# A change to a kernel

A Trainium2 kernel in raw Bass. Each change is traced through the code before it is run; then its result is given, and at the end why.

## The inputs

From the reference program:

~~~python
D_MODEL = 1024
BATCH = 1
SEQ = 512
DEPTH = 2
EPS = 1e-6
NEG = -1e30
FORCE = 1e4
GDN_DK = 128
GDN_DV = 128
GDN_HEADS = (D_MODEL // 2) // GDN_DV
GDN_QK = GDN_HEADS * GDN_DK
GDN_V = GDN_HEADS * GDN_DV
GDN_CONV = 4
GDN_CHUNK = 64
NSA_DH = 64
NSA_HEADS = (D_MODEL // 2) // NSA_DH
NSA_GROUPS = 2
NSA_Q = NSA_HEADS * NSA_DH
NSA_KV = NSA_GROUPS * NSA_DH
CMP_LEN = 32
CMP_STRIDE = 16
CMP_HIDDEN = 2 * NSA_DH
SLC_LEN = 64
SLC_TOPK = 8
WINDOW = 512
Q_BLOCK = 128
GLA_HEADS = 4
GLA_DK = (D_MODEL // 2) // GLA_HEADS
GLA_DV = D_MODEL // GLA_HEADS
GLA_QK = GLA_HEADS * GLA_DK
GLA_V = GLA_HEADS * GLA_DV
GLA_RANK = 16
GLA_TAU = 16.0
GLA_CHUNK = 64
D_FF = ((8 * D_MODEL // 3 + 127) // 128) * 128
FFN_CONV = 3
EVEN_SPLITS = (2 * GDN_QK + GDN_V, GDN_HEADS, GDN_HEADS, GDN_V, NSA_Q, 6 * NSA_KV, 3 * NSA_HEADS)
EVEN_IN = 2 * GDN_QK + GDN_V + 2 * GDN_HEADS + GDN_V + NSA_Q + 6 * NSA_KV + 3 * NSA_HEADS
EVEN_OUT = GDN_V + NSA_Q
_drawn_inputs = setup_inputs
def setup_inputs(seed: int = 0) -> dict:
    key = jax.random.key(seed)
    ks = jax.random.split(key, 24)
    NE = (DEPTH + 1) // 2
    NO = DEPTH // 2
    f32 = jnp.float32
    def dense(k, shape, fan_in):
        return jax.random.normal(k, shape, f32) * (fan_in ** -0.5)
    def gain(k, shape):
        return 1.0 + 0.05 * jax.random.normal(k, shape, f32)
    def small(k, shape, s=0.02):
        return s * jax.random.normal(k, shape, f32)
    dt = jnp.exp(jax.random.uniform(ks[10], (NE, GDN_HEADS), f32, math.log(1e-3), math.log(1e-1)))
    return {
        "x": jax.random.normal(ks[0], (BATCH, SEQ, D_MODEL), f32),
        "norm_gains": gain(ks[1], (DEPTH, 4, D_MODEL)),
        "ffn_w_in": dense(ks[2], (DEPTH, D_MODEL, 2 * D_FF), D_MODEL),
        "ffn_conv_w": dense(ks[3], (DEPTH, FFN_CONV, 2 * D_FF), FFN_CONV),
        "ffn_conv_b": small(ks[4], (DEPTH, 2 * D_FF)),
        "ffn_w_out": dense(ks[5], (DEPTH, D_FF, D_MODEL), D_FF),
        "hyb_w_in": dense(ks[6], (NE, D_MODEL, EVEN_IN), D_MODEL),
        "hyb_w_out": dense(ks[7], (NE, EVEN_OUT, D_MODEL), EVEN_OUT),
        "gdn_conv_w": dense(ks[8], (NE, GDN_CONV, 2 * GDN_QK + GDN_V), GDN_CONV),
        "gdn_A_log": jnp.log(jax.random.uniform(ks[9], (NE, GDN_HEADS), f32, 1.0, 16.0)),
        "gdn_dt_bias": dt + jnp.log(-jnp.expm1(-dt)),
        "gdn_o_norm": gain(ks[11], (NE, GDN_DV)),
        "nsa_cmp_pe": small(ks[12], (NE, 2, CMP_LEN, NSA_DH)),
        "nsa_cmp_w1": dense(ks[13], (NE, 2, CMP_LEN * NSA_DH, CMP_HIDDEN), CMP_LEN * NSA_DH),
        "nsa_cmp_b1": small(ks[14], (NE, 2, CMP_HIDDEN)),
        "nsa_cmp_w2": dense(ks[15], (NE, 2, CMP_HIDDEN, NSA_DH), CMP_HIDDEN),
        "gla_w_in": dense(ks[16], (NO, D_MODEL, ODD_IN), D_MODEL),
        "gla_a_w2": dense(ks[17], (NO, GLA_RANK, GLA_QK), GLA_RANK),
        "gla_a_b": small(ks[18], (NO, GLA_QK), 0.1),
        "gla_o_norm": gain(ks[19], (NO, GLA_DV)),
        "gla_w_out": dense(ks[20], (NO, GLA_V, D_MODEL), GLA_V),
    }
def setup_inputs(seed=0):
    import zlib
    import numpy as np
    out = dict(_drawn_inputs(seed))
    spreads = {}
    factors = {'nsa_cmp_pe': 4.612, 'nsa_cmp_b1': 4.79}
    for name, (base, spread) in spreads.items():
        noise = np.random.default_rng([zlib.crc32(name.encode()), seed]).standard_normal(out[name].shape)
        drawn = base * np.exp(spread * noise) if base else spread * noise
        out[name] = __import__('jax').numpy.asarray(drawn.astype(out[name].dtype))
    for name, factor in factors.items():
        out[name] = (out[name] * factor).astype(out[name].dtype)
    return out
~~~

## The kernel

This version passes the check below. Parts that the changes do not touch are left out, as marked.

~~~python
from contextlib import ExitStack
import concourse.bass as bass
from concourse import mybir
F32 = mybir.dt.float32
F16 = mybir.dt.float16
ALU = mybir.AluOpType
ACT = mybir.ActivationFunctionType
AX_X = mybir.AxisListType.X
P = 128
D = 1024
S = 512
DB = D // P
NT = S // P
# ... lines 14 to 16 left out
SLOTS = 4
H = 4
GC = 4
NH = 8
# ... lines 21 to 28 left out
HIN, OUTB, FIN, GIN = 27, DB, 2 * FB, 25
C_HIN, O_HIN = 0, 0
# ... lines 31 to 45 left out
ROWS, QKV, QB, KC, VC, KSW, VSW, GA = 0, 1, 13, 17, 18, 19, 21, 23
ALR, GQ, GK, GV, GR = 0, 1, 5, 9, 17
PARAM = {}
# ... lines 49 to 61 left out
def build(nc, out_x, in_x, in_par, in_msk, in_w, in_fo, in_w1, in_w2, in_aw2):
    with ExitStack() as ctx:
# ... lines 64 to 67 left out
        bank = [ctx.enter_context(nc.psum_tensor(f"bank{i}", [P, S], F32)) for i in range(8)]
        x = sb("x", [P, DB, S])
        hh = sb("hh", [P, DB, S], F16)
        hl = sb("hl", [P, DB, S], F16)
# ... lines 72 to 80 left out
        hf = sb("hf", [P, 2, S])
        rln = sb("rln", [P, S])
        rstd = sb("rstd", [P, S])
        epsc = sb("epsc", [P, 4])
        onec = sb("onec", [P, 1])
# ... lines 86 to 89 left out
        def pr(name, i=0, n=1):
            a = PARAM[name][0] + i
            return par[:, a:a + n]
        def mk(name):
            return msk[:, MASKS[name][0]:MASKS[name][1]]
        ident = mk("ident")
        ones = sb("ones", [P, P])[:, :]
        zero = sb("zero", [1, S], F16)
        def view(at, *dims):
            n = 1
            for d in dims:
                n *= d
            assert at + n <= ARENA, (at, n)
            v = arena[:, at:at + n]
            if len(dims) == 1:
                return v
            if len(dims) == 2:
                return v.rearrange("p (a b) -> p a b", b=dims[1])
            return v.rearrange("p (a b c) -> p a b c", b=dims[1], c=dims[2])
# ... lines 109 to 114 left out
        QKVS = view(0, 12, S)
        AK = view(6144, H, NT, P)
        AQ = view(8192, H, NT, P)
        TT = view(10240, H, NT, P)
        UU = view(12288, H, NT, P)
        XX = view(14336, H, NT, P)
        BM = view(16384, H, NT, P)
        KD = view(18432, H, NT, P)
        EE = view(20480, 3, S)
# ... lines 124 to 126 left out
        VTP = view(27136, 2 * S).bitcast(F16).rearrange("p (l b n c) -> p l b n c", l=2, b=2, c=P)
        VBD = view(28160, 2, 4 * DH)
        KCM = view(28672, NCP).bitcast(F16).rearrange("p (l c) -> p l c", l=2)
# ... lines 130 to 136 stand in the diff
        KCF = view(8448, 2, S)
        VF = view(20992, 2, S)
        W1 = view(10496, 2 * CL // 8, 8 * P)
# ... lines 140 to 151 left out
        GT, BT, GLB, EGT, BEG, EKD, EGL = (small[:, 16 * i:16 * i + 16] for i in range(7))
        NMX = small[:, 112:114]
        LS = small[:, 128:144]
        RC = small[:, 144:152]
        CMX, CLS, CRC = small[:, 160:192], small[:, 192:224], small[:, 224:256]
        NA = small[:, 256:257]
# ... lines 158 to 178 left out
        s_msk = sem("masks_loaded")
# ... lines 180 to 205 left out
        v_link = sem("vector_step")
        a_link = sem("scalar_step")
# ... lines 208 to 240 left out
        vl, al, gl_ = [0], [0], [0]
        PASSES = ((0, 0), (0, 1), (1, 0))
        def link(eng, ins, signal, at):
            ins.then_inc(signal, 1)
            at[0] += 1
            eng.wait_ge(signal, at[0])
        def tiles(a):
            return a.rearrange("p (n c) -> p n c", c=P)
# ... lines 249 to 261 left out
        def split_hi(act, c, it=0, n=0):
            if c >= C_END:
                return
            act.wait_ge(w_dma[c % SLOTS], it * (n // SLOTS * 16) + 16 * (c // SLOTS + 1))
            if c >= SLOTS:
                act.wait_ge(w_used, it * n + (c - SLOTS + 1))
            k = kb_of(c) * P
            act.activation(whi[:, c % SLOTS, 0:k], raw[:, c % SLOTS, 0:k], ACT.Copy, scale=WS).then_inc(w_hi, 1)
# ... lines 270 to 276 left out
        def chunk(pe, c, o, mh, ml, k0=0, first=True, last=True, it=0, n=0):
            pe.wait_ge(w_lo, it * n + (c + 1))
            if first and o >= SLOTS:
                no = n if kb_of(c) == DB and n != 12 else 4
                pe.wait_ge(b_free[o % SLOTS], it * (no // SLOTS) + o // SLOTS)
            s, nk = c % SLOTS, kb_of(c)
            for k in range(nk):
                wh, wl = whi[:, s, k * P:(k + 1) * P], wlo[:, s, k * P:(k + 1) * P]
                pe.matmul(bank[o % SLOTS][:, :], wh, mh[:, k0 + k, :], start=(first and k == 0), stop=False)
                pe.matmul(bank[o % SLOTS][:, :], wh, ml[:, k0 + k, :], start=False, stop=False)
                m = pe.matmul(bank[o % SLOTS][:, :], wl, mh[:, k0 + k, :], start=False, stop=(last and k == nk - 1))
            m.then_inc(w_used, 1)
# ... lines 289 to 303 left out
        def project(pe, c, o, count, e):
            first_two(pe, c, o, s_h, DB * (e // 2))
            peel = 2 + (count - 2) % SLOTS
            for i in range(2, peel):
                chunk(pe, c + i, o + i, hh, hl)
            with pe.Fori(0, (count - peel) // SLOTS) as it:
                for j in range(SLOTS):
                    chunk(pe, c + peel + j, o + peel + j, hh, hl, it=it, n=SLOTS)
# ... lines 312 to 320 left out
        def was_read(eng, o, it=0, n=0):
            eng.wait_ge(b_free[o % SLOTS], it * (n // SLOTS) + (o // SLOTS + 1))
# ... lines 323 to 332 left out
        def act_rstd(act, e):
            act.preload_act_table_set("natural_log_exp_and_others")
            act.wait_ge(s_sum, e + 1)
            act.activation(rln[:, :], bank[4][:, :], ACT.Ln, bias=epsc[:, 0:1]).then_inc(s_ln, 1)
            act.wait_ge(s_ln, e + 1)
            act.activation(rstd[:, :], rln[:, :], ACT.Exp, scale=-0.5).then_inc(s_rstd, 1)
        def act_pre(act, e):
            base = DB * (e // 2)
            for d in range(DB):
                if e:
                    x_updated(act, e - 1, d)
# ... lines 344 to 349 stand in the diff
                act.activation(hh[:, d, :], hf[:, d % 2, :], ACT.Copy).then_inc(s_hh, 1)
        def dve_pre(dve, e):
            base = DB * (e // 2)
            def low(d):
                dve.wait_ge(s_hh, base + d + 1)
                dve.tensor_tensor(hl[:, d, :], hf[:, d % 2, :], hh[:, d, :], ALU.subtract).then_inc(s_h, 1)
# ... lines 356 to 366 left out
        def dve_post(dve, e):
            base = DB * (e // 2)
            dve.wait_ge(s_rstd, e + 1)
            for d in range(DB):
                dve.scalar_tensor_tensor(out=y[:, d, :], in0=y[:, d, :], scalar=gain[:, e * DB + d:e * DB + d + 1],
                                         in1=rstd[:, :], op0=ALU.mult, op1=ALU.mult).then_inc(s_yn, 1)
                if d % 2:
                    dve.wait_ge(s_yn, base + d + 1)
                    dve.tensor_tensor(x[:, d, :], x[:, d, :], y[:, d, :], ALU.add).then_inc(s_xr[0], 1)
        def pool_post(pool, e):
            for d in range(0, DB, 2):
                pool.wait_ge(s_yn, DB * (e // 2) + d + 1)
                pool.tensor_tensor(x[:, d, :], x[:, d, :], y[:, d, :], ALU.add).then_inc(s_xr[1], 1)
        def act_output(act, c, o, d, it=0, nc_=0, no=0):
# ... lines 381 to 383 left out
            act.activation(sq[:, at, :], src, ACT.Square, scale=1 / WS).then_inc(s_sq, 1)
            act.activation(y[:, at, :], src, ACT.Copy, scale=1 / WS).then_inc(b_free[o % SLOTS], 1)
# ... lines 386 to 412 left out
        def act_ffn(act, L):
            act.preload_act_table_set("silu_and_others")
            c0, o0 = C_FIN[L], O_FIN[L]
            with act.Fori(0, FIN // SLOTS) as it:
                for j in range(SLOTS):
# ... lines 418 to 422 left out
                    act.activation(cu[:, j, :], bank[(o0 + j) % SLOTS][:, :], ACT.Identity,
                                   scale=fcw[:, bass.ds(k + 2 * 2 * FIN, 1)], bias=par[:, bass.ds(k + PARAM["fcb"][0], 1)]
# ... lines 425 to 443 left out
        def dve_ffn(dve, L):
            c0, o0 = C_FIN[L], O_FIN[L]
            with dve.Fori(0, FIN // SLOTS) as it:
                for j in range(SLOTS):
# ... lines 448 to 451 left out
                    dve.scalar_tensor_tensor(out=cu[:, j, 1:S], in0=b[:, 0:S - 1],
                                             scalar=fcw[:, bass.ds(k + 2 * FIN, 1)], in1=cu[:, j, 1:S],
                                             op0=ALU.mult, op1=ALU.add).then_inc(s_c1, 1)
                    dve.wait_ge(s_c1, it * SLOTS + (24 + L * FIN + j + 1))
                    dve.scalar_tensor_tensor(out=cu[:, j, 2:S], in0=b[:, 0:S - 2],
                                             scalar=fcw[:, bass.ds(k, 1)], in1=cu[:, j, 2:S],
                                             op0=ALU.mult, op1=ALU.add).then_inc(b_free[(o0 + j) % SLOTS], 1)
                    if j % 2:
# ... lines 460 to 468 left out
                        dve.tensor_tensor(gl[:, at, :], g32, gh[:, at, :], ALU.subtract).then_inc(s_g, 1)
# ... lines 470 to 476 left out
        def act_hybrid_in(act):
            act.preload_act_table_set("silu_and_others")
            def silu(i):
                was_read(act, O_HIN + QKV + i)
                act.activation(QKVS[:, i, :], QKVS[:, i, :], ACT.Silu).then_inc(s_qs, 1)
            def leave(o, out, func=ACT.Copy, scale=1 / WS):
                act.activation(out, bank[o % SLOTS][:, :], func, scale=scale).then_inc(b_free[o % SLOTS], 1)
            def high(o, out):
# ... lines 485 to 490 stand in the diff
                    leave(o, ROWT)
                elif o < QB:
                    i = o - QKV
                    act.activation(QKVS[:, i, :], bank[o % SLOTS][:, :], ACT.Identity,
                                   scale=gcw[:, i * GC + 3:i * GC + 4]).then_inc(s_cv, 1)
                    if i:
                        silu(i - 1)
                elif o < KC:
                    if o == QB:
                        silu(11)
                    high(o, QBP[:, 0, o - QB, :])
# ... lines 502 to 505 left out
                elif o < GA:
                    leave(o, VF[:, o - VSW, :])
                else:
                    leave(o, GAT[:, o - GA, :], ACT.Silu)
# ... lines 510 to 515 stand in the diff
                    dve.wait_ge(s_cv, i + 1)
                    for t in (1, 2, 3):
                        m = dve.scalar_tensor_tensor(
                            out=QKVS[:, i, t:S], in0=bank[o % SLOTS][:, 0:S - t], scalar=gcw[:, i * GC + 3 - t:i * GC + 4 - t],
                            in1=QKVS[:, i, t:S], op0=ALU.mult, op1=ALU.add)
# ... lines 521 to 524 left out
                elif QB <= o < KC or KSW <= o < VSW:
                    i, pair = (o - QB, QBP) if o < KC else (o - KSW, KSP)
                    dve.wait_ge(s_qh, i + 1 if o < KC else KC - QB + i + 1)
# ... lines 528 to 537 stand in the diff
                    for q in range(CL):
                        for j, (a, b) in enumerate(PASSES):
                            m = pe.matmul(bank[4 + g][:, t * NCP:t * NCP + NC], W1P[r, (t * CL + q) // 8, a, q % 8 * P:(q % 8 + 1) * P],
                                          BLKP[r, b, t, q * NC:(q + 1) * NC], start=(q == 0 and j == 0),
# ... lines 542 to 548 stand in the diff
                    m = pe.transpose(bank[6 + b][:, n * P:(n + 1) * P], VF[:, b, n * P:(n + 1) * P], ident)
                m.then_inc(s_vt, 1)
        def pe_compress_out(pe):
            pe.wait_ge(s_hs, 4)
            pe.matmul(bank[5][:, 0:2 * NCP], W2[:, 0, :], HS[:, 0, :, :].rearrange("p g c -> p (g c)"), start=True, stop=True)
            for g in range(2):
# ... lines 555 to 563 stand in the diff
                dve.memset(VBD[:, :, :], 0.0).then_inc(s_clr, 1)
            k = o - W1_AT
            if 0 <= k < 8:
                dve.wait_ge(s_wh, k + 1)
                dve.scalar_tensor_tensor(out=W1P[:, k, 1, :], in0=W1[:, k, :], scalar=WS, in1=W1P[:, k, 0, :],
                                         op0=ALU.mult, op1=ALU.subtract).then_inc(s_wl, 1)
            t = o - BLK_AT
            if 0 <= t < 2:
                pe_ = PARAM["pe"][0]
                was_read(dve, O_HIN + KC + t)
                src = KCF[:, t, :].rearrange("p (c r) -> p r c", r=CS)
                for a in range(2):
                    dve.tensor_tensor(BLK[:, t, a * CS:(a + 1) * CS, :], src[:, :, a:a + NC],
                                      along(par[:, pe_ + t * CL + a * CS:pe_ + t * CL + (a + 1) * CS], NC),
                                      ALU.add).then_inc(s_blk, 1)
            t = o - BLK_AT - 1
            if 0 <= t < 2:
                dve.wait_ge(s_bh16, t + 1)
                dve.tensor_tensor(BLKP[:, 1, t, :], BLK[:, t, :, :].rearrange("p q c -> p (q c)"), BLKP[:, 0, t, :],
                                  ALU.subtract).then_inc(s_bl16, 1)
            if o == GA + 1:
                for b in range(2):
                    dve.wait_ge(s_vh, b + 1)
                    dve.tensor_tensor(VTP[:, 1, b, :, :], tiles(bank[6 + b][:, :]), VTP[:, 0, b, :, :],
                                      ALU.subtract).then_inc(s_vtk, 1)
            if o == GA + 3:
                dve.wait_ge(s_kch, 2)
                for g in range(2):
                    r = slice(g * DH, (g + 1) * DH)
                    dve.tensor_tensor(KCM[r, 1, :], bank[5][r, g * NCP:(g + 1) * NCP], KCM[r, 0, :],
                                      ALU.subtract).then_inc(s_kcm, 1)
# ... lines 595 to 598 left out
        def act_compress(act, o):
# ... lines 600 to 602 left out
            if 0 <= k < 8:
                if k:
                    act.wait_ge(s_wl, k)
                act.activation(W1P[:, k, 0, :], W1[:, k, :], ACT.Copy, scale=WS).then_inc(s_wh, 1)
# ... lines 607 to 610 left out
            if o == GA:
                act.wait_ge(s_hid, 1)
                act.wait_ge(s_clr, 1)
                for t in range(2):
                    for g in range(2):
                        act.activation(HS[:, t, g, 0:NC], bank[4 + g][:, t * NCP:t * NCP + NC], ACT.Silu, scale=1 / WS,
                                       bias=pr("b1", t)).then_inc(s_hs, 1)
            if o == GA + 1:
                for b in range(2):
                    act.wait_ge(s_vt, b + 1)
                    act.activation(VTP[:, 0, b, :, :], tiles(bank[6 + b][:, :]), ACT.Copy).then_inc(s_vh, 1)
            if o == GA + 2:
                act.wait_ge(s_kv, 1)
# ... lines 624 to 650 stand in the diff
                was_read(pe, o)
            for g in range(2):
                r = slice(g * DH, (g + 1) * DH)
# ... lines 654 to 677 left out
        def dve_cmp(dve):
            rows = CSC.rearrange("p n (h c) -> p (n h) c", c=NCP)
            cadd, c01 = mk("cadd").rearrange("p (n c) -> p n c", c=NCP), mk("c01").rearrange("p (n c) -> p n c", c=NCP)
            for a in range(2):
                dve.wait_ge(s_cs, a + 1)
                link(dve, dve.tensor_tensor(heads(CSC)[:, :, 4 * a:4 * a + 4, :],
                                            bank[2 + a][:, :].rearrange("p (n h c) -> p n h c", h=4, c=NCP),
# ... lines 685 to 691 stand in the diff
            dve.wait_ge(s_sg, 1)
            link(dve, dve.tensor_tensor(CRC.rearrange("p (n h) -> p n h", h=NH), CRC.rearrange("p (n h) -> p n h", h=NH),
                                        SIG[:, :, 32:40], ALU.mult), v_link, vl)
# ... lines 695 to 701 stand in the diff
                                ).then_inc(s_cpt, 1)
            for n in range(NT):
# ... lines 704 to 709 left out
        def pe_attention(pe):
            pe.wait_ge(s_vtk, 2)
            for u in range(UNITS + 4):
# ... lines 713 to 732 left out
                if u >= 4:
# ... lines 734 to 742 left out
                                          VTP[:, b_, b, k, h // 4 * DH:h // 4 * DH + DH], start=(k == 0 and j == 0),
                                          stop=(k == i and j == 2))
# ... lines 745 to 751 stand in the diff
                pe.wait_ge(s_om, i)
            for k in range(4):
                m = pe.transpose(bank[3][:, k * P:(k + 1) * P], ACC[:, i, k * P:(k + 1) * P], ident)
            m.then_inc(s_at, 1)
        def act_attention(act):
            act.wait_ge(s_cm, 1)
            act.activation(CSC[:, :, :], CSC[:, :, :], ACT.Exp, scale=DH ** -0.5).then_inc(s_ce, 1)
            def high(i):
                act.wait_ge(s_at, i + 1)
                act.activation(hh[:, 4:8, i * P:(i + 1) * P], tiles(bank[3][:, :]), ACT.Copy).then_inc(s_omh, 1)
            for u in range(UNITS + 2):
# ... lines 763 to 778 left out
                act.activation(PP[:, u % 3, 0:keys], SM[:, u % 2, 0:keys], ACT.Exp, scale=-1.0,
                               bias=NMX[:, u % 2:u % 2 + 1], accum_out=LS[:, v % 2 * NH + h:v % 2 * NH + h + 1]
# ... lines 781 to 784 left out
        def dve_attention(dve):
            def low(i):
                dve.wait_ge(s_omh, i + 1)
                t = slice(i * P, (i + 1) * P)
                dve.tensor_tensor(hl[:, 4:8, t], tiles(bank[3][:, :]), hh[:, 4:8, t], ALU.subtract).then_inc(s_om, 1)
# ... lines 790 to 802 left out
            for u in range(UNITS + 3):
# ... lines 804 to 811 left out
                if u >= 3:
# ... lines 813 to 815 left out
                    dve.tensor_tensor(PTP[:, 1, w % 3, 0:keys], bank[TB[w % 3]][:, 0:keys], PTP[:, 0, w % 3, 0:keys],
                                      ALU.subtract).then_inc(s_pl, 1)
                if u % NH == 4 and u > NH:
                    combine(u // NH - 1)
                if u % (2 * NH) == 14 and u > 2 * NH:
                    low(u // (2 * NH) - 1)
# ... lines 822 to 839 stand in the diff
                pe.matmul(bank[4][:, :], mk("sel")[0:H, h * P:(h + 1) * P], G[:, :], start=True, stop=True).then_inc(s_gb, 1)
                pe.wait_ge(s_nn, 5 + h)
                if h:
                    pe.wait_ge(s_ak, h)
                else:
                    pe.wait_ge(s_gt, 2)
                q, k, v = (tiles(QKVS[:, a + h, :]) for a in (0, 4, 8))
# ... lines 847 to 856 left out
                for n in range(NT):
                    m = pe.transpose(bank[7][:, n * P:(n + 1) * P], k[:, n, :], ident)
                m.then_inc(s_kt, 1)
# ... lines 860 to 890 stand in the diff
                act.activation(EE[:, 1, :], EE[:, 1, :], ACT.Exp).then_inc(s_ex, 1)
                if h:
                    act.wait_ge(s_qg, h)
                act.activation(EE[:, 2, :], bank[4][:, :], ACT.Exp).then_inc(s_eg, 1)
        def pool_gdn(pool):
            for h in range(H):
                pool.wait_ge(s_ex, 2 * h + 1)
                link(pool, pool.tensor_tensor(tiles(EE[:, 0, :]), tiles(EE[:, 0, :]), spread(mk("strict"), NT), ALU.mult),
                     g_link, gl_)
                pool.tensor_tensor(tiles(EE[:, 0, :]), tiles(EE[:, 0, :]), along(BT[:, h * NT:(h + 1) * NT], P),
# ... lines 901 to 906 left out
                pool.tensor_tensor(QKVS[:, h, :], QKVS[:, h, :], EE[:, 2, :], ALU.mult).then_inc(s_qg, 1)
            for lv in range(7):
                for h in range(H):
                    if lv == 0:
                        pool.wait_ge(s_ak, h + 1)
                    elif lv == 1:
                        pool.wait_ge(s_tt, h + 1)
                    else:
                        pool.wait_ge(s_xp, (lv - 2) * H + h + 1)
# ... lines 916 to 938 stand in the diff
                c = slice(h * NT, (h + 1) * NT)
                dve.wait_ge(s_gb, h + 1)
                if h:
                    dve.wait_ge(s_aq, h)
                dve.tensor_tensor(tiles(EE[:, 0, :]), tiles(bank[4][:, :]), along(GT[:, c], P), ALU.subtract).then_inc(s_d, 1)
                dve.wait_ge(s_d, h + 1)
                dve.tensor_scalar(EE[:, 1, :], EE[:, 0, :], 0.0, None, ALU.min).then_inc(s_dd, 1)
                dve.tensor_scalar(EE[:, 0, :], EE[:, 0, :], 0.0, None, ALU.max).then_inc(s_dd, 1)
                dve.wait_ge(s_kt, h + 1)
                dve.tensor_tensor(KD[:, h, :, :], tiles(bank[7][:, :]), along(EKD[:, c], P), ALU.mult)
# ... lines 949 to 954 left out
                dve.tensor_tensor(AK[:, h, :, :], tiles(bank[5][:, :]), tiles(EE[:, 0, :]), ALU.mult).then_inc(s_ak, 1)
                dve.wait_ge(s_e2, h + 1)
                dve.tensor_tensor(AQ[:, h, :, :], tiles(bank[6][:, :]), tiles(EE[:, 1, :]), ALU.mult).then_inc(s_aq, 1)
        def pe_inverse(pe):
            for h in range(H):
                pe.wait_ge(s_tt, h + 1)
                if h == 0:
                    pe.wait_ge(s_bv, H)
                for n in range(NT):
                    m = pe.transpose(bank[h][:, n * P:(n + 1) * P], TT[:, h, n, :], ident)
                m.then_inc(s_ut, 1)
            for lv in range(1, 7):
# ... lines 967 to 989 stand in the diff
                dve.tensor_tensor(TT[:, h, :, :], spread(ident, NT), BM[:, h, :, :], ALU.subtract).then_inc(s_tt, 1)
            for h in range(H):
                dve.wait_ge(s_ut, h + 1)
# ... lines 993 to 1005 stand in the diff
                act.activation(XX[:, i % H, :, :], tiles(bank[i % H][:, :]), ACT.Copy).then_inc(s_xx, 1)
        def pe_gdn_scan(pe):
            for h in range(H):
                pe.wait_ge(s_uu, 6 * H + h + 1)
                for n in range(NT):
                    m = pe.matmul(bank[h][:, n * P:(n + 1) * P], UU[:, h, n, :], QKVS[:, 8 + h, n * P:(n + 1) * P],
                                  start=True, stop=True)
                m.then_inc(s_u, 1)
                for n in range(NT):
                    m = pe.matmul(bank[4 + h][:, n * P:(n + 1) * P], QKVS[:, 4 + h, n * P:(n + 1) * P], UU[:, h, n, :],
# ... lines 1016 to 1037 left out
            for h in range(H):
                pe.wait_ge(s_hq, h + 1)
                pe.matmul(bank[4 + h][:, :], ones, EE[:, h % 2, :], start=True, stop=True).then_inc(s_hsum, 1)
        def act_gdn_scan(act):
            for h in range(H):
                act.wait_ge(s_u, h + 1)
                act.activation(US[:, h, :, :], tiles(bank[h][:, :]), ACT.Copy).then_inc(s_us, 1)
                act.wait_ge(s_w, h + 1)
                act.activation(WT[:, h, :, :], tiles(bank[4 + h][:, :]), ACT.Copy).then_inc(s_wt, 1)
            for n in range(NT):
                act.wait_ge(s_oo, n + 1)
                act.activation(OA[:, :, n, :], tiles(bank[4 + n][:, :]), ACT.Copy).then_inc(s_oa, 1)
            act.wait_ge(s_oa, NT)
            def rst(h):
                act.wait_ge(s_hsum, h + 1)
                if h >= 2:
                    act.wait_ge(s_on, h - 1)
                act.activation(hf[:, h % 2, :], bank[4 + h][:, :], ACT.Ln, bias=epsc[:, 2:3]).then_inc(s_hln, 1)
                act.wait_ge(s_hln, h + 1)
                act.activation(hf[:, h % 2, :], hf[:, h % 2, :], ACT.Exp, scale=-0.5).then_inc(s_hr, 1)
# ... lines 1058 to 1326 left out
        def _(sp):
# ... lines 1328 to 1346 left out
            sp.dma_start(msk[:, :], in_msk).then_inc(s_msk, 16)
# ... lines 1348 to 1366 left out
            sp.wait_ge(s_out, 16 * DB)
        @block.tensor
# ... lines 1369 to 1375 stand in the diff
            chunk(pe, GA + 1, GA + 1, hh, hl)
            pe_compress_out(pe)
            chunk(pe, GA + 2, GA + 2, hh, hl)
            chunk(pe, GA + 3, GA + 3, hh, hl)
# ... lines 1380 to 1391 left out
            pe_sum(pe, 6)
            pe_ffn(pe, 1)
# ... lines 1394 to 1404 stand in the diff
            act_gdn_scan(act)
            act_outproj(act, C_HOUT, O_HOUT)
# ... lines 1407 to 1426 left out
        def _(dve):
            dve.memset(ones, 1.0).then_inc(s_cst, 1)
            dve.memset(zero[:, :], 0.0).then_inc(s_cst, 1)
            dve.memset(epsc[:, 0:1], D * EPS).then_inc(s_cst, 1)
            dve.memset(epsc[:, 1:2], EPS).then_inc(s_cst, 1)
            dve.memset(epsc[:, 2:3], P * EPS).then_inc(s_cst, 1)
            dve.memset(epsc[:, 3:4], 2 * P * EPS).then_inc(s_cst, 1)
            dve.memset(onec[:, :], 1.0).then_inc(s_cst, 1)
            dve.wait_ge(s_par, 16)
            dve.tensor_scalar(gain[:, :], pr("gain", 0, 8 * DB), D ** 0.5, None, ALU.mult).then_inc(s_cst, 1)
            dve.tensor_scalar(fcw[:, :], pr("fcw", 0, 2 * FIN * FC), 1 / WS, None, ALU.mult).then_inc(s_cst, 1)
            dve.tensor_scalar(gcw[:, :], pr("gcw", 0, 12 * GC), 1 / WS, None, ALU.mult).then_inc(s_cst, 1)
            dve.tensor_scalar(hon[:, 0:1], pr("gon"), P ** 0.5, None, ALU.mult).then_inc(s_cst, 1)
            dve.tensor_scalar(hon[:, 1:3], pr("lon", 0, 2), (2 * P) ** 0.5, None, ALU.mult).then_inc(s_cst, 1)
# ... lines 1441 to 1548 left out
~~~

## The check

Each version is built for the chip and then run in the instruction-level simulator with its race detector on. The run must end, and the outputs must be finite and agree with the reference within bounds. A version can fail by a data race, a semaphore race, a deadlock, NaN or inf, wrong values, a read of memory that it has not written, or a refusal by the build. The simulator fills memory that was never written with NaN and refuses most reads of bytes that still belong to an earlier tile. The race detector takes semaphore waits and drains, with what follows from them, as order. Queue order serves between TensorE's matmuls and transposes, except in the row-tile case below; on another engine it does not order a compute instruction's write after an earlier compute instruction's read, whatever the distance. It also counts as data races, when nothing orders them, two engines on one PSUM bank and 32-partition quadrant, reads included; two matmuls from different row tiles of one tiling mode into one bank and quadrant; and two Pool instructions in which different Q7 cores both read or both write the same 16 partitions, the cores being counted from each operand's start partition. A wait on an engine's compute instruction covers its earlier compute instructions. Most reads of SBUF or PSUM bytes last written under another tensor's name are refused, padding included.

## Change 1, to the kernel above

~~~diff
--- before.py
+++ after.py
@@ -130,7 +130,8 @@
         SIG = view(28704, NT, 64)
         G = view(28960, S)[0:H]
         ROWT = view(28960, S)
-        GZ = view(18944, 3, S)[0:H]
+        SQT = view(22016, 2, S)
+        GZ = view(23040, 2, S)[0:H]
         BLKP = view(6144, 2 * CL * NC).bitcast(F16).rearrange("p (l t m) -> p l t m", l=2, t=2)
         BLK = view(18944, 2, CL, NC)
         HS = view(8192, 2, 2, NCP)
@@ -344,6 +345,9 @@
                 else:
                     act.wait_ge(s_x[2 * d // DB], 16)
                 act.activation(sq[:, d, :], x[:, d, :], ACT.Square).then_inc(s_sq, 1)
+            if e == 0:
+                split_hi(act, 0)
+                split_hi(act, 1)
             act_rstd(act, e)
             for d in range(DB):
                 act.wait_ge(s_hf, base + d + 1)
@@ -485,6 +489,7 @@
                 act.activation(out, bank[o % SLOTS][:, :], ACT.Copy, scale=1 / WS).then_inc(s_qh, 1)
             for o in range(HIN):
                 split_hi(act, o + 2)
+                act_early(act, o)
                 act_compress(act, o)
                 summed(act, o)
                 if o == ROWS:
@@ -510,6 +515,7 @@
         def dve_hybrid_in(dve):
             for o in range(HIN):
                 split_lo(dve, o + 2)
+                dve_early(dve, o)
                 dve_compress(dve, o)
                 if QKV <= o < QB:
                     i = o - QKV
@@ -528,10 +534,102 @@
                     dve.scalar_tensor_tensor(out=pair[:, 1, i, :], in0=bank[o % SLOTS][:, :], scalar=1 / WS,
                                              in1=pair[:, 0, i, :], op0=ALU.mult, op1=ALU.subtract
                                              ).then_inc(b_free[o % SLOTS], 1)
-        W1_AT, BLK_AT = 9, VC + 1
+        W1_AT, BLK_AT = 5, VC + 1
+        N_AT = QB
+        G_AT = QB
+        def pe_early(pe, o):
+            if o == G_AT:
+                pe.wait_ge(s_msk, 16)
+                was_read(pe, O_HIN + ROWS)
+                for n in range(NT):
+                    m = pe.transpose(bank[4][:, n * P:(n + 1) * P], ROWT[:, n * P:(n + 1) * P], ident)
+                m.then_inc(s_rt, 1)
+            i = o - N_AT - 1
+            if 0 <= i < 8:
+                pe.wait_ge(s_nq, i + 1)
+                if i >= 2:
+                    pe.wait_ge(s_nl, i - 1)
+                pe.matmul(bank[6 + i % 2][:, :], ones, SQT[:, i % 2, :], start=True, stop=True).then_inc(s_ns, 1)
+            if o == G_AT + 5:
+                for n in range(NT):
+                    pe.wait_ge(s_gg, n + 1)
+                    pe.transpose(bank[5][:, n * H:(n + 1) * H], G[:, n * P:(n + 1) * P], ident[0:H, 0:H])
+                for h in range(H):
+                    m = pe.matmul(bank[5][:, 16 + h * NT:16 + (h + 1) * NT], mk("sel")[0:H, h * P:(h + 1) * P],
+                                  G[:, P - 1:S:P], start=True, stop=True)
+                m.then_inc(s_gtr, 1)
+        def act_early(act, o):
+            i = o - N_AT
+            if 0 <= i < 8:
+                act.wait_ge(s_qs, i + 1)
+                if i >= 2:
+                    act.wait_ge(s_ns, i - 1)
+                act.activation(SQT[:, i % 2, :], QKVS[:, i, :], ACT.Square).then_inc(s_nq, 1)
+            i = o - N_AT - 1
+            if i == 0:
+                act.preload_act_table_set("natural_log_exp_and_others")
+            if 0 <= i < 8:
+                act.wait_ge(s_ns, i + 1)
+                if i >= 2:
+                    act.wait_ge(s_nn, i - 1)
+                act.activation(hf[:, i % 2, :], bank[6 + i % 2][:, :], ACT.Ln, bias=epsc[:, 1:2]).then_inc(s_nl, 1)
+                act.wait_ge(s_nl, i + 1)
+                act.activation(hf[:, i % 2, :], hf[:, i % 2, :], ACT.Exp, scale=-0.5).then_inc(s_nr, 1)
+            if o == G_AT + 2:
+                act.wait_ge(s_rt, 1)
+                act.activation(SIG[:, :, 0:56], tiles(bank[4][:, :])[:, :, 32:88], ACT.Exp, scale=-1.0).then_inc(s_se, 1)
+                act.activation(NA[0:H, :], pr("alog")[0:H], ACT.Exp).then_inc(s_ga, 1)
+            if o == G_AT + 3:
+                link(act, act.activation(GZ[:, 0, :], ROWT[0:H, :], ACT.Identity, bias=pr("dtb")[0:H]), a_link, al)
+                link(act, act.activation(GZ[:, 1, :], GZ[:, 0, :], ACT.Abs), a_link, al)
+                link(act, act.activation(GZ[:, 1, :], GZ[:, 1, :], ACT.Exp, scale=-1.0), a_link, al)
+                act.activation(GZ[:, 1, :], GZ[:, 1, :], ACT.Ln, bias=onec[0:H, 0:1]).then_inc(s_ga, 1)
+            if o == G_AT + 6:
+                act.wait_ge(s_gt, 2)
+                act.activation(EGT, GT, ACT.Exp).then_inc(s_ge, 1)
+                act.activation(EGL, GLB, ACT.Exp).then_inc(s_ge, 1)
+                act.wait_ge(s_gk, 1)
+                act.activation(EKD, EKD, ACT.Exp).then_inc(s_ge, 1)
+            if o == GA:
+                act.preload_act_table_set("silu_and_others")
+        def dve_early(dve, o):
+            i = o - N_AT - 1
+            if 0 <= i < 8:
+                dve.wait_ge(s_nr, i + 1)
+                if i < 4:
+                    dve.scalar_tensor_tensor(out=QKVS[:, i, :], in0=QKVS[:, i, :], scalar=P ** -0.5, in1=hf[:, i % 2, :],
+                                             op0=ALU.mult, op1=ALU.mult).then_inc(s_nn, 1)
+                else:
+                    dve.tensor_tensor(QKVS[:, i, :], QKVS[:, i, :], hf[:, i % 2, :], ALU.mult).then_inc(s_nn, 1)
+            if o == G_AT + 2:
+                dve.wait_ge(s_se, 1)
+                link(dve, dve.tensor_scalar(SIG[:, :, 0:56], SIG[:, :, 0:56], 1.0, None, ALU.add), v_link, vl)
+                dve.reciprocal(SIG[:, :, 0:56], SIG[:, :, 0:56]).then_inc(s_sg, 1)
+            if o == G_AT + 4:
+                dve.wait_ge(s_ga, 2)
+                link(dve, dve.scalar_tensor_tensor(out=GZ[:, 1, :], in0=GZ[:, 0, :], scalar=0.0, in1=GZ[:, 1, :],
+                                                   op0=ALU.max, op1=ALU.add), v_link, vl)
+                link(dve, dve.tensor_scalar(GZ[:, 1, :], GZ[:, 1, :], NA[0:H, :], -1.0, ALU.mult, ALU.mult), v_link, vl)
+                for n in range(NT):
+                    t = slice(n * P, (n + 1) * P)
+                    dve.tensor_tensor_scan(G[:, t], ones[0:H, :], GZ[:, 1, t], 0.0, ALU.mult, ALU.add).then_inc(s_gg, 1)
+            if o == G_AT + 5:
+                dve.wait_ge(s_gtr, 1)
+                dve.wait_ge(s_sg, 1)
+                dve.tensor_copy(GT.rearrange("p (h n) -> p n h", n=NT), bank[5][:, 0:16].rearrange("p (n h) -> p n h", n=NT)
+                                ).then_inc(s_gt, 1)
+                dve.tensor_copy(GLB, bank[5][:, 16:32]).then_inc(s_gt, 1)
+                link(dve, dve.tensor_copy(BT.rearrange("p (h n) -> p n h", n=NT), SIG[:, :, 0:H]), v_link, vl)
+                dve.wait_ge(s_gt, 2)
+                dve.tensor_tensor(EKD, GLB, GT, ALU.subtract).then_inc(s_gk, 1)
+            if o == G_AT + 7:
+                dve.wait_ge(s_ge, 1)
+                dve.tensor_tensor(BEG, BT, EGT, ALU.mult).then_inc(s_gk, 1)
         def pe_compress_in(pe):
             pe.wait_ge(s_wl, 8)
             pe.wait_ge(s_bl16, 2)
+            pe.wait_ge(s_gt, 2)
+            pe.wait_ge(s_nl, 8)
             for t in range(2):
                 for g in range(2):
                     r = slice(g * DH, (g + 1) * DH)
@@ -542,7 +640,6 @@
                                           stop=(q == CL - 1 and j == 2))
             m.then_inc(s_hid, 1)
         def pe_compress_v(pe):
-            pe.wait_ge(s_msk, 16)
             for b in range(2):
                 was_read(pe, O_HIN + VSW + b)
                 for n in range(NT):
@@ -555,9 +652,6 @@
                 m = pe.matmul(bank[5][0:NCP, 64 + g * DH:64 + (g + 1) * DH], HS[:, 1, g, :], W2[:, 1, 0:DH],
                               start=True, stop=True)
             m.then_inc(s_kv, 1)
-            for n in range(NT):
-                m = pe.transpose(bank[4][:, n * P:(n + 1) * P], ROWT[:, n * P:(n + 1) * P], ident)
-            m.then_inc(s_rt, 1)
         def dve_compress(dve, o):
             if o == 0:
                 dve.memset(HS[:, :, :, :], 0.0).then_inc(s_clr, 1)
@@ -624,27 +718,6 @@
                 for g in range(2):
                     r = slice(g * DH, (g + 1) * DH)
                     act.activation(KCM[r, 0, :], bank[5][r, g * NCP:(g + 1) * NCP], ACT.Copy).then_inc(s_kch, 1)
-        def act_gates(act):
-            act.preload_act_table_set("natural_log_exp_and_others")
-            act.wait_ge(s_rt, 1)
-            act.activation(SIG[:, :, 0:56], tiles(bank[4][:, :])[:, :, 32:88], ACT.Exp, scale=-1.0).then_inc(s_se, 1)
-            link(act, act.activation(GZ[:, 0, :], ROWT[0:H, :], ACT.Identity, bias=pr("dtb")[0:H]), a_link, al)
-            link(act, act.activation(GZ[:, 1, :], GZ[:, 0, :], ACT.Abs), a_link, al)
-            link(act, act.activation(GZ[:, 1, :], GZ[:, 1, :], ACT.Exp, scale=-1.0), a_link, al)
-            act.activation(GZ[:, 1, :], GZ[:, 1, :], ACT.Ln, bias=onec[0:H, 0:1]).then_inc(s_ga, 1)
-            act.activation(NA[0:H, :], pr("alog")[0:H], ACT.Exp).then_inc(s_ga, 1)
-        def dve_gates(dve):
-            dve.wait_ge(s_se, 1)
-            link(dve, dve.tensor_scalar(SIG[:, :, 0:56], SIG[:, :, 0:56], 1.0, None, ALU.add), v_link, vl)
-            dve.reciprocal(SIG[:, :, 0:56], SIG[:, :, 0:56]).then_inc(s_sg, 1)
-        def dve_decays(dve):
-            dve.wait_ge(s_ga, 2)
-            link(dve, dve.scalar_tensor_tensor(out=GZ[:, 2, :], in0=GZ[:, 0, :], scalar=0.0, in1=GZ[:, 1, :],
-                                               op0=ALU.max, op1=ALU.add), v_link, vl)
-            link(dve, dve.tensor_scalar(GZ[:, 2, :], GZ[:, 2, :], NA[0:H, :], -1.0, ALU.mult, ALU.mult), v_link, vl)
-            for n in range(NT):
-                t = slice(n * P, (n + 1) * P)
-                dve.tensor_tensor_scan(G[:, t], ones[0:H, :], GZ[:, 2, t], 0.0, ALU.mult, ALU.add).then_inc(s_gg, 1)
         def pe_cmp(pe):
             pe.wait_ge(s_kcm, 6)
             for o in range(HIN - SLOTS, HIN):
@@ -685,7 +758,6 @@
                                             cadd.unsqueeze(2).to_broadcast([P, NT, 4, NCP]), ALU.add), v_link, vl)
             link(dve, dve.tensor_reduce(CMX, rows, AX_X, ALU.max), v_link, vl)
             dve.tensor_tensor(rows, rows, along(CMX, NCP), ALU.subtract).then_inc(s_cm, 1)
-            dve_gates(dve)
             dve.wait_ge(s_ce, 1)
             link(dve, dve.tensor_reduce(CLS, rows, AX_X, ALU.add), v_link, vl)
             link(dve, dve.reciprocal(CRC, CLS), v_link, vl)
@@ -695,7 +767,6 @@
             link(dve, dve.tensor_tensor(rows, rows, along(CRC, NCP), ALU.mult), v_link, vl)
             dve.tensor_tensor(heads(CSC), heads(CSC), c01.unsqueeze(2).to_broadcast([P, NT, NH, NCP]),
                               ALU.mult).then_inc(s_cp, 1)
-            dve_decays(dve)
             for a in range(2):
                 dve.wait_ge(s_ct, a + 1)
                 dve.tensor_copy(CPT[:, 2 * a:2 * a + 2, :], bank[2 + a][:, :].rearrange("p (n c) -> p n c", n=2)
@@ -745,7 +816,6 @@
                     m.then_inc(s_pv, 1)
                     if w % (2 * NH) == 6 and i:
                         pe_attention_out(pe, i - 1)
-            pe_attention_out(pe, NT - 1)
         def pe_attention_out(pe, i):
             pe.wait_ge(s_acc, i + 1)
             if i:
@@ -822,18 +892,6 @@
             combine(2 * NT - 1)
             low(NT - 1)
         def pe_gdn_prep(pe):
-            for n in range(NT):
-                pe.wait_ge(s_gg, n + 1)
-                pe.transpose(bank[6][:, n * H:(n + 1) * H], G[:, n * P:(n + 1) * P], ident[0:H, 0:H])
-            for h in range(H):
-                m = pe.matmul(bank[6][:, 16 + h * NT:16 + (h + 1) * NT], mk("sel")[0:H, h * P:(h + 1) * P],
-                              G[:, P - 1:S:P], start=True, stop=True)
-            m.then_inc(s_gtr, 1)
-            for i in range(8):
-                pe.wait_ge(s_nq, i + 1)
-                if i >= 2:
-                    pe.wait_ge(s_nl, i - 1)
-                pe.matmul(bank[i % 2][:, :], ones, EE[:, i % 2, :], start=True, stop=True).then_inc(s_ns, 1)
             for h in range(H):
                 if h:
                     pe.wait_ge(s_eg, h)
@@ -860,31 +918,11 @@
                 if h:
                     pe.wait_ge(s_bv, h)
                 else:
-                    pe.wait_ge(s_nl, 8)
+                    pe_attention_out(pe, NT - 1)
                 for n in range(NT):
                     m = pe.transpose(bank[0][:, n * P:(n + 1) * P], v[:, n, :], ident)
                 m.then_inc(s_vr, 1)
         def act_gdn_prep(act):
-            act.wait_ge(s_gt, 2)
-            act.activation(EGT, GT, ACT.Exp).then_inc(s_ge, 1)
-            act.activation(EGL, GLB, ACT.Exp).then_inc(s_ge, 1)
-            act.wait_ge(s_gk, 1)
-            act.activation(EKD, EKD, ACT.Exp).then_inc(s_ge, 1)
-            def rst(i):
-                act.wait_ge(s_ns, i + 1)
-                if i >= 2:
-                    act.wait_ge(s_nn, i - 1)
-                act.activation(hf[:, i % 2, :], bank[i % 2][:, :], ACT.Ln, bias=epsc[:, 1:2]).then_inc(s_nl, 1)
-                act.wait_ge(s_nl, i + 1)
-                act.activation(hf[:, i % 2, :], hf[:, i % 2, :], ACT.Exp, scale=-0.5).then_inc(s_nr, 1)
-            for i in range(8):
-                act.wait_ge(s_qs, i + 1)
-                if i >= 2:
-                    act.wait_ge(s_ns, i - 1)
-                act.activation(EE[:, i % 2, :], QKVS[:, i, :], ACT.Square).then_inc(s_nq, 1)
-                if i:
-                    rst(i - 1)
-            rst(7)
             for h in range(H):
                 act.wait_ge(s_dd, 2 * (h + 1))
                 act.activation(EE[:, 0, :], EE[:, 0, :], ACT.Exp, scale=-1.0).then_inc(s_ex, 1)
@@ -916,23 +954,6 @@
                     m = mk("lev")[:, lv * P:(lv + 1) * P]
                     pool.tensor_tensor(BM[:, h, :, :], AK[:, h, :, :], spread(m, NT), ALU.mult).then_inc(s_b, 1)
         def dve_gdn_prep(dve):
-            dve.wait_ge(s_gtr, 1)
-            dve.wait_ge(s_sg, 1)
-            dve.tensor_copy(GT.rearrange("p (h n) -> p n h", n=NT), bank[6][:, 0:16].rearrange("p (n h) -> p n h", n=NT)
-                            ).then_inc(s_gt, 1)
-            dve.tensor_copy(GLB, bank[6][:, 16:32]).then_inc(s_gt, 1)
-            link(dve, dve.tensor_copy(BT.rearrange("p (h n) -> p n h", n=NT), SIG[:, :, 0:H]), v_link, vl)
-            dve.wait_ge(s_gt, 2)
-            dve.tensor_tensor(EKD, GLB, GT, ALU.subtract).then_inc(s_gk, 1)
-            dve.wait_ge(s_ge, 1)
-            dve.tensor_tensor(BEG, BT, EGT, ALU.mult).then_inc(s_gk, 1)
-            for i in range(8):
-                dve.wait_ge(s_nr, i + 1)
-                if i < 4:
-                    dve.scalar_tensor_tensor(out=QKVS[:, i, :], in0=QKVS[:, i, :], scalar=P ** -0.5, in1=hf[:, i % 2, :],
-                                             op0=ALU.mult, op1=ALU.mult).then_inc(s_nn, 1)
-                else:
-                    dve.tensor_tensor(QKVS[:, i, :], QKVS[:, i, :], hf[:, i % 2, :], ALU.mult).then_inc(s_nn, 1)
             dve.wait_ge(s_ge, 3)
             dve.wait_ge(s_gk, 2)
             for h in range(H):
@@ -967,23 +988,26 @@
                 for h in range(H):
                     pe.wait_ge(s_uu, (lv - 1) * H + h + 1)
                     pe.wait_ge(s_b, lv * H + h + 1)
-                    pe.wait_ge(s_tt, (lv - 1) * H + h + 1)
+                    if lv >= 3:
+                        pe.wait_ge(s_tt, (lv - 2) * H + h + 1)
                     for n in range(NT):
                         m = pe.matmul(bank[h][:, n * P:(n + 1) * P], BM[:, h, n, :], UU[:, h, n, :], start=True, stop=True)
                     m.then_inc(s_xp, 1)
                 for h in range(H):
                     pe.wait_ge(s_xx, (lv - 1) * H + h + 1)
                     if lv == 1:
+                        break
+                    for n in range(NT):
+                        m = pe.transpose(bank[h][:, n * P:(n + 1) * P], UU[:, h, n, :], ident)
+                    m.then_inc(s_zt, 1)
+                for h in range(H):
+                    pe.wait_ge(s_xx, (lv - 1) * H + h + 1)
+                    pe.wait_ge(s_tt, (lv - 1) * H + h + 1 if lv > 1 else H)
+                    if lv == 1:
                         pe.wait_ge(s_aq, H)
                     for n in range(NT):
                         m = pe.matmul(bank[4 + h][:, n * P:(n + 1) * P], TT[:, h, n, :], XX[:, h, n, :], start=True, stop=True)
                     m.then_inc(s_zu, 1)
-                for h in range(H):
-                    if lv == 6:
-                        break
-                    for n in range(NT):
-                        m = pe.matmul(bank[h][:, n * P:(n + 1) * P], XX[:, h, n, :], TT[:, h, n, :], start=True, stop=True)
-                    m.then_inc(s_zt, 1)
         def dve_inverse(dve):
             for h in range(H):
                 dve.wait_ge(s_b, h + 1)
@@ -993,13 +1017,13 @@
                 dve.tensor_copy(UU[:, h, :, :], tiles(bank[h][:, :])).then_inc(s_uu, 1)
             for lv in range(1, 7):
                 for h in range(H):
+                    if lv == 1:
+                        break
+                    dve.wait_ge(s_zt, (lv - 2) * H + h + 1)
+                    dve.tensor_copy(TT[:, h, :, :], tiles(bank[h][:, :])).then_inc(s_tt, 1)
+                for h in range(H):
                     dve.wait_ge(s_zu, (lv - 1) * H + h + 1)
                     dve.tensor_tensor(UU[:, h, :, :], UU[:, h, :, :], tiles(bank[4 + h][:, :]), ALU.subtract).then_inc(s_uu, 1)
-                for h in range(H):
-                    if lv == 6:
-                        break
-                    dve.wait_ge(s_zt, (lv - 1) * H + h + 1)
-                    dve.tensor_tensor(TT[:, h, :, :], TT[:, h, :, :], tiles(bank[h][:, :]), ALU.subtract).then_inc(s_tt, 1)
         def act_inverse(act):
             for i in range(6 * H):
                 act.wait_ge(s_xp, i + 1)
@@ -1369,7 +1393,10 @@
         def _(pe):
             pe.wait_ge(s_cst, CONSTS)
             pe_sum(pe, 0)
-            project(pe, C_HIN, O_HIN, GA, 0)
+            project(pe, C_HIN, O_HIN, 2 + 2 * SLOTS, 0)
+            for o in range(2 + 2 * SLOTS, GA):
+                pe_early(pe, o)
+                chunk(pe, o, o, hh, hl)
             pe_compress_in(pe)
             chunk(pe, GA, GA, hh, hl)
             pe_compress_v(pe)
@@ -1394,11 +1421,9 @@
         @block.scalar
         def _(act):
             act.wait_ge(s_cst, CONSTS)
-            split_hi(act, 0)
-            split_hi(act, 1)
             act_pre(act, 0)
             act_hybrid_in(act)
-            act_gates(act)
+            act.preload_act_table_set("natural_log_exp_and_others")
             act_attention(act)
             act_gdn_prep(act)
             act_inverse(act)
~~~

### Trace

**Step 1. Inventory.**
- Views: `GZ` moves from 18944 to 23040 and goes from 3 to 2 rows. `SQT` is new at 22016.
- `act_pre`: `split_hi` 0 and 1 now follow the squares.
- `act_early`, `dve_early`: called each trip of the input loops.
- `W1_AT` goes from 9 to 5. `pe_early` adds work on banks 4, 5, 6, 7 with `s_rt`, `s_ns`, `s_gtr`.
- `pe_compress_in` gains waits `s_gt` 2 and `s_nl` 8. `pe_compress_v` loses the `s_msk` wait. The `ROWT` transposes move.
- `act_gates`, `dve_gates`, `dve_decays` are removed.
- The last `pe_attention_out` moves into `pe_gdn_prep`, h=0, before bank 0. Norm and decay work leaves gdn prep.
- Inverse: `TT` becomes a transpose of `UU`; `s_tt`, `s_zt` are reindexed.
- `project` count goes from 23 to 10; chunks 10 to 22 are unrolled.

**Step 2. Arena.** `SQT` is 22016 to 23040 and `GZ` 23040 to 24064. `EE` and `VF` end at 22016. `BLK`, 18944 to 20928, is clear of the new `GZ`. Lines 124 to 126 are left out. The gap 22016 to 27136 is 5120 words, which is what `GAT`, `QBP` and `KSP` would need (2048, 2048, 1024), though their order is unseen. If `GAT` is first, its writes start at o=23. `QBP` there would collide at o=13. The printed lines do not settle this.

**Step 3. The shorter `project`.** Here `peel = 2 + 8 % 4 = 2`, and there are two trips with static o = 2, 3, 4, 5. Does `if first and o >= SLOTS` drop a needed wait for o=2 and o=3 on trip 1? Trip 1 writes bank 2 for chunk 6 with only `w_lo >= 7`. That increment comes from `split_lo(6)`, at the top of DVE trip 4, after DVE finished trip 2's bank 2 reads. DVE had also waited `s_cv` for ACT's read. A wait on an engine's compute instruction covers its earlier compute instructions, so chunk 6 is ordered. Chunk 7 waits `w_lo >= 8`, after DVE trip 3, so bank 3 is ordered too. Chunk 8 waits `b_free[0] >= 1 + 1`. Unrolled chunk 10 waits `b_free[2] >= 2`, and chunk 22 waits `b_free[2] >= 5`; both are right.

**Step 4. The norm pipeline.** ACT trip 13 squares i=0 (`s_qs` 1 exists since trip 2). PE trip 14 waits `s_nq` 1 and writes bank 6. ACT trip 14 squares i=1, then waits `s_ns` 1. PE reaches that after chunk 13, which needs `w_lo` 14 (DVE trip 11) and `b_free[1]` 3 (o=9). Middle, i=3: PE trip 17 waits `s_nq` 4 (ACT trip 16) and `s_nl` 2. ACT trip 17 waits `s_ns` 4, then `s_nn` 2 (DVE trip 15). Last, i=7: PE, ACT and DVE all meet at trip 21. No edge points forward, so there is no cycle. `SQT` reuse waits `s_ns`, and `hf` reuse waits `s_nn`.

**Step 5. Older uses of `hf` and bank 4.** ACT's first `hf` write follows `s_ns` 1, from PE work behind `s_h`, which follows DVE's `low` and `s_hh`. Bank 4's `Ln` read in `act_rstd` precedes the same chain.

**Step 6. Gates and decays.** PE trip 13 waits `was_read(pe, O_HIN + ROWS)` and transposes `ROWT`. ACT trip 15 waits `s_rt`, then writes `SIG` and `NA` (`s_ga` 1). DVE trip 15 gives `s_sg`. ACT trip 16 makes `GZ` with links (`s_ga` 2). DVE trip 17 waits `s_ga` 2 and scans into `G`, which lies over `ROWT`. PE's `ROWT` read is covered by ACT's `s_rt` wait, and ACT's read by its links. PE trip 18 issues `s_ns` 5 before waiting `s_gg`, so ACT trip 18's wait on `s_ns` 5 is not held by `s_gg`. DVE trip 18 copies bank 5, ACT trip 19 waits `s_gt` 2, and DVE trip 20 waits `s_ge` 1. The in-place `GZ[:, 1]` steps are linked.

**Step 7. Tables.** `silu(11)` runs at o=13; the exp and log set loads at o=14. At o=23 `silu_and_others` loads before `act_compress` and the `GAT` Silu. The set is switched again before `act_attention`. No Silu falls between 14 and 22.

**Step 8. Banks into compression.** `pe_compress_in` writes banks 4 and 5. `s_gt` 2 covers DVE's bank 5 reads and, through `s_se`, ACT's bank 4 read. `s_nl` 8 covers banks 6 and 7. The Trainium skill's PSUM page makes two engines on one bank and quadrant an error, reads included; these waits order them. If `GAT` lies over `SQT` and `GZ`, its writes follow ACT's waits on `s_ns` 8 and `s_gt` 2.

**Step 9. Early `W1_AT` and `s_msk`.** ACT trip 6 waits `s_wl` 1, given by DVE trip 5 after `s_wh` 1: no cycle. Whether the `W1` and mask DMAs are issued soon enough depends on lines 1328 to 1366, mostly left out. `split_hi` 0 and 1 after the squares only delay DVE's `split_lo`; the squares wait on `s_x` alone.

**Step 10. Attention end.** `pe_gdn_prep` h=0 now writes bank 4 and, in lines partly left out, 5 to 7 before `s_acc` NT is waited. The last visible PE wait chain, for the last PV, should cover the transpose and score banks, since DVE raises `s_pl` after them. Only the last PV result bank stays unread, and its number is left out. Deadlock? DVE's `low(NT - 1)` needs `s_omh`, ACT needs `s_at`, and PE reaches it using `s_nn` 5 and `s_gt` 2, both old; lines 847 to 856 are partly hidden. DVE's first `EE` write waits `s_gb` 1, after PE's attention work.

**Step 11. Inverse, level 1.** Is `TT` equal to what it was? The old pair kept `TT` the transpose of `UU`, so copying transpose(`UU`) is the same matrix. Level 1 uses the initial `TT` (`s_tt` H). The `break` leaves `s_zt` at 0.

**Step 12. Levels 2 to 6.** Level 2: PE waits `s_uu` 4+h+1, then `s_xx` 4+h+1 before transposing into bank h. DVE waits `s_zt` h+1 and raises `s_tt` to 4+h+1; PE waits that value before `s_zu`. Level 3's product into bank h waits `s_tt` (3-2)*4+h+1, exactly level 2's copy. Level 6 waits 20+h+1, the last value. `TT` overwrites follow the previous level's `s_zu`; `UU` updates follow `s_zt` and `s_zu`. The scan waits `s_uu` 24+h+1 of 28, and bank h was released by `s_tt`. Totals stay 20 for `s_zt` and 24 for `s_tt`.

**Step 13. Live ranges.** `GT` to `EGL` lie in `small` 0 to 112, clear of `NMX` and `LS`. `SIG` and `G` already had to survive attention. Link counters are advanced in program order outside `Fori`.

**Step 14. Weighing.** No printed line yields a fault. The riskiest new access is PE's bank h transpose beside DVE and ACT reads in the inverse, closed by `pe.wait_ge(s_tt, (lv - 2) * H + h + 1)` and the `s_xx` wait. The remaining doubts are the hidden PV bank, the view at 22016 and the DMA order. The forecast is a pass, with a data race the likeliest alternative.

Verdict before the run: it passes the check (chance of passing: 77 in 100).

### Result

The version passed the check.

## Why change 1 passed

A near version deadlocked:

~~~text
DeadlockException: Deadlock detected!
simulate(): machine quiescent with 57 timeline(s) still parked — deadlock:
  core 0 I-3099: parked on SemWait { wait: SyncWait { sync_type: semaphore, id: 207, ant_name: Some("inverse_ready"), wait_mode: sem_ge_imm, wait_value: Some(5), wait_reg: None }, receive_overhead_ns: 29 }
  core 0 I-6898: parked on SemWait { wait: SyncWait { sync_type: semaphore, id: 210, ant_name: Some("x_summed"), wait_mode: sem_ge_imm, wait_value: Some(5), wait_reg: None }, receive_overhead_ns: 8 }
[cut]
~~~

From that version to this one:

~~~diff
--- before.py
+++ after.py
@@ -989,5 +989,6 @@
                     pe.wait_ge(s_uu, (lv - 1) * H + h + 1)
                     pe.wait_ge(s_b, lv * H + h + 1)
-                    pe.wait_ge(s_tt, (lv - 1) * H + h + 1)
+                    if lv >= 3:
+                        pe.wait_ge(s_tt, (lv - 2) * H + h + 1)
                     for n in range(NT):
                         m = pe.matmul(bank[h][:, n * P:(n + 1) * P], BM[:, h, n, :], UU[:, h, n, :], start=True, stop=True)
@@ -1002,5 +1003,5 @@
                 for h in range(H):
                     pe.wait_ge(s_xx, (lv - 1) * H + h + 1)
-                    pe.wait_ge(s_tt, lv * H + h + 1 if lv > 1 else H)
+                    pe.wait_ge(s_tt, (lv - 1) * H + h + 1 if lv > 1 else H)
                     if lv == 1:
                         pe.wait_ge(s_aq, H)
~~~

The place most likely to break is the reordered inverse. `s_tt` starts at H = 4. The level-2 copies in `dve_inverse` raise it to 5..8, and each copy waits on `s_zt`, which PE raises only after that level's products and ACT's `XX` copies.

The near version made the level-2 products wait `(lv - 1) * H + h + 1` = 5 for h = 0, an increment that depends on those same products. Its message shows a wait parked on `inverse_ready` >= 5, likely this one; the `x_summed` wait is likely downstream. Its later wait `lv * H + h + 1` was also wrong: 9 at level 2 and 25..28 at level 6, while the total is 24.

Now `if lv >= 3:` skips the level-2 wait. Level 3 waits 5..8, the previous level's copies, and the `TT` product waits 5..8 at level 2 and 21..24 at level 6.

Skipping is safe for bank h. Level 1 makes no transpose, and ACT's read of bank h is covered by PE's level-1 `s_xx` wait. The rule comes from the code: a wait may name only an increment that does not depend on work behind it.

On a chip. No chip run of this version is shown, and a pass in the simulator leaves that open.

The trace in hindsight. The forecast was right. Step 12 decided it: the `TT` product's wait at level 2 is met by DVE's copy, and level 3's wait names exactly level 2's copies. It did not spell out why level 2's products need no `s_tt` wait; the `s_xx` wait does that. 

Step 2 left the placement of `GAT`, `QBP` and `KSP` open, step 9 the DMA order, and step 10 the last PV bank. All rested on left-out lines; the pass settles these doubts for the simulator only.

To carry over. When a stage is moved ahead of another inside a level loop, recompute each semaphore wait at the first and last level, and check that the awaited increment does not depend on instructions queued behind the wait.
